# A change to a kernel

A Trainium2 kernel in raw Bass. Each change is traced through the code before it is run; then its result is given, and at the end why.

## The inputs

From the reference program:

~~~python
D_MODEL = 1024
BATCH = 1
SEQ = 1024
DEPTH = 2
DEC_BATCH = 1
DEC_SEQ = 32
PAST_LEN = 512
CHUNK = 64
CONV_W = 4
A_HEADS = 8
A_DK = 128
A_DV = 128
A_QK = A_HEADS * A_DK
A_VW = A_HEADS * A_DV
A_CONV_CH = 2 * A_QK + A_VW
B_HEADS = 16
B_HD = 64
B_W = B_HEADS * B_HD
BAND_CHUNKS = 8
BAND_ROWS = BAND_CHUNKS * CHUNK
MAX_REL = 128
C_HEADS = 8
C_DK = 128
C_DV = 256
C_QK = C_HEADS * C_DK
C_VW = C_HEADS * C_DV
GATE_RANK = 16
GATE_TAU = 16.0
GLA_BLOCK = 16
MEM_LEN = 256
M_HEADS = 4
M_HD = 128
M_W = M_HEADS * M_HD
EPS = 1e-6
L0_SPLITS = (A_CONV_CH, A_HEADS, A_HEADS, A_VW, B_W, B_W, B_W, B_W)
L1_SPLITS = (C_QK, C_QK, C_VW, GATE_RANK, C_VW)
L0_IN = sum(L0_SPLITS)
L1_IN = sum(L1_SPLITS)
kernel_name = 'hybrid_streaming_encoder_step'
~~~

The reference program's inputs, by name, type and shape:

~~~text
x_prompt: float32 [1, 1024, 1024]
x_sample: float32 [1, 32, 1024]
mem_prompt: float32 [1, 256, 1024]
state_l0_gdn_conv: float32 [1, 3, 3072]
state_l0_gdn: float32 [1, 8, 128, 128]
cache_l0_band_k: float32 [1, 512, 16, 64]
cache_l0_band_v: float32 [1, 512, 16, 64]
cache_l0_mem_k: float32 [1, 256, 4, 128]
cache_l0_mem_v: float32 [1, 256, 4, 128]
state_l1_gla: float32 [1, 8, 128, 256]
cache_l1_mem_k: float32 [1, 256, 4, 128]
cache_l1_mem_v: float32 [1, 256, 4, 128]
l0_norm_g: float32 [1024]
l0_w_in: float32 [1024, 8208]
l0_conv_w: float32 [4, 3072]
l0_a_log: float32 [8]
l0_dt_bias: float32 [8]
l0_a_onorm_g: float32 [128]
l0_b_q_g: float32 [64]
l0_b_k_g: float32 [64]
l0_b_rel_bias: float32 [16, 257]
l0_w_out: float32 [2048, 1024]
l0_mnorm_g: float32 [1024]
l0_mem_norm_g: float32 [1024]
l0_w_mkv: float32 [1024, 1024]
l0_mk_g: float32 [128]
l0_w_mq: float32 [1024, 1024]
l0_mq_g: float32 [128]
l0_w_mo: float32 [512, 1024]
l1_norm_g: float32 [1024]
l1_w_in: float32 [1024, 6160]
l1_w_gate_up: float32 [16, 1024]
l1_gate_bias: float32 [1024]
l1_c_onorm_g: float32 [256]
l1_w_out: float32 [2048, 1024]
l1_mnorm_g: float32 [1024]
l1_mem_norm_g: float32 [1024]
l1_w_mkv: float32 [1024, 1024]
l1_mk_g: float32 [128]
l1_w_mq: float32 [1024, 1024]
l1_mq_g: float32 [128]
l1_w_mo: float32 [512, 1024]
~~~

## The kernel

This version passes the check below. Parts that the changes do not touch are left out, as marked.

~~~python
import math
from contextlib import ExitStack
import concourse.bass as bass
from concourse import mybir
F32 = mybir.dt.float32
ACT = mybir.ActivationFunctionType
ALU = mybir.AluOpType
AX = mybir.AxisListType
ds = bass.ds
D = 1024
KD = D // 128
NP, NS = 1024, 32
NTOK = NP + NS
TILES = 9
PAD = TILES * 128
CHUNK = 64
NCH = NP // CHUNK
# ... lines 18 to 23 left out
def wait(eng, sem, value):
    if not isinstance(value, int) or value > 0:
        eng.wait_ge(sem, value)
def semaphores(nc, ctx, prefix):
    made = []
    def sem(name):
        made.append(nc.alloc_semaphore(name=prefix + name))
        return made[-1]
# ... lines 32 to 39 left out
    for buf, src, loaded in loads:
        sp.dma_start(buf, src).then_inc(loaded, 16)
def over_tiles(eng, first, second, behind=True):
# ... lines 43 to 55 left out
MEM, M_H, M_D = 256, 4, 128
def turn_input(nc, ident, ones, eps, x_in, xT, gain, hT, ahead):
    with ExitStack() as ctx:
        def sb(n, shape):
            return ctx.enter_context(nc.sbuf_tensor("turn_" + n, shape, F32))
        sem = semaphores(nc, ctx, "turn_")
# ... lines 62 to 72 left out
        BY_DVE = (2, 5)
# ... lines 74 to 76 left out
        with nc.Block() as block:
            @block.sync
            def _(sp):
                for t in range(TILES):
                    src = x_in[1] if t == TILES - 1 else x_in[0][128 * t:128 * t + 128, :]
# ... lines 82 to 165 left out
def gdn(nc, ident, ones, eps, hT, W, w_ld, w_in, conv_w, conv_state, a_log, dt_bias, onorm_g, state_in,
        gate_rows, o_dram, conv_p, conv_s, state_p, state_s, mem, mem_layers, mem_T, xT, xT_dram, OF, S3, ahead):
    with ExitStack() as ctx:
        def sb(name, shape):
            return ctx.enter_context(nc.sbuf_tensor("gdn_" + name, shape, F32))
        sem = semaphores(nc, ctx, "gdn_")
# ... lines 172 to 181 left out
        U = sb("U", [128, 3, 3 + NP + 3 + CHUNK])
# ... lines 183 to 185 left out
        zs = xT[:, 7, 0:NTOK]
# ... lines 187 to 205 left out
        S, Sn = S3[:, 0:2, :], S3[:, 2, :]
# ... lines 207 to 215 left out
        pj = ctx.enter_context(nc.psum_tensor("gdn_pj", [128, 2, 512], F32))
        P3 = ctx.enter_context(nc.psum_tensor("gdn_P3", [128, 3, 512], F32))
# ... lines 218 to 242 left out
        proj_done, proj_out = sem("proj_done"), sem("proj_out")
# ... lines 244 to 255 left out
        su_done, s_ok, o_done, o_add, o_sq = sem("su_done"), sem("s_ok"), sem("o_done"), sem("o_add"), sem("o_sq")
# ... lines 257 to 263 left out
        FILL_NEXT = {"turn": 8, "k": 4, "q": 4, "qk": 3, "v": 3, "level": 3, "chain": 2, "ws": 2, "su": 1}
        FILL_LAST = {"turn": 4, "k": 4, "q": 4, "qk": 3, "v": 3, "level": 2, "chain": 2, "ws": 2, "su": 0}
# ... lines 266 to 291 left out
        with nc.Block() as block:
# ... lines 293 to 401 left out
            def _(pe):
# ... lines 403 to 440 left out
                def head(h, more, before):
                    steps = project(h + 1) if more else mem_steps()
                    FILL = FILL_NEXT if more else FILL_LAST
# ... lines 444 to 560 left out
                first = project(0)
# ... lines 562 to 606 left out
            def _(act):
                def proj_copy(n, m):
                    j, (c0, w) = ORDER[m // 3], JOBS[m % 3]
                    act.wait_ge(proj_done, n * 12 + m + 1)
                    if j == 3:
                        wait(act, silu_z, n * 1)
                        dst = zraw[:, c0:c0 + w]
                    else:
# ... lines 615 to 619 left out
                        dst = U[:, j, 3 + c0:3 + c0 + w]
                        if c0 + w > NP:
                            w = NP - c0
                            act.activation(dst[:, 0:w], pj[:, m % 2, 0:w], ACT.Copy)
                            dst = U[:, j, 6 + NP:6 + NTOK]
# ... lines 625 to 639 left out
                def head(h, more, before):
                    ends = PROJ_ENDS if more else MEM_ENDS
                    left = list(range(len(ends)))
                    FILL = FILL_NEXT if more else FILL_LAST
                    steps_at = places(FILL)
                    def jobs(steps):
                        while left and ends[left[0]] <= steps:
                            if more:
                                proj_copy(h + 1, left.pop(0))
                            else:
                                mem_copy(left.pop(0))
# ... lines 651 to 783 left out
            def _(dve):
# ... lines 785 to 801 left out
                def head(h, more, before):
# ... lines 803 to 894 left out
                    for c in range(N):
                        t, a, P, _ = chunk(c)
                        src = S[:, c % 2, :] if c < NCH else Ss[:, :]
                        dst = S[:, (c + 1) % 2, :] if c < NCH else Sn[:, :]
# ... lines 899 to 930 left out
                def step(ins):
# ... lines 932 to 972 left out
            def _(pool):
# ... lines 974 to 1009 left out
                def conv_values(n, steps):
                    w = NP + 3 + CHUNK
                    for i in steps:
# ... lines 1013 to 1019 left out
                        if i == 0 or i % 2:
                            dst = tap if i else conv[:, 2, :]
# ... lines 1022 to 1080 left out
PAIRS = B_H // 2
REL = 128
BAND = 9 * CHUNK
UNITS = NCH + 1
# ... lines 1085 to 1089 left out
def band(nc, ident, ones, eps, hT, W, w_ld, w_in, q_g, k_g, rel_bias, cache_k, cache_v, bias_rows,
# ... lines 1091 to 1093 left out
    with ExitStack() as ctx:
        def sb(n, shape):
            return ctx.enter_context(nc.sbuf_tensor("band_" + n, shape, F32))
        sem = semaphores(nc, ctx, "band_")
# ... lines 1098 to 1106 left out
        sqs, rss = sb("sqs", [128, 2, NS]), sb("rss", [128, 2, NS])
        Qz = [sb(f"Qz{p}", [128, UNITS, 2, 64]) for p in range(2)]
        KN = [sb(f"KN{p}", [128, NTOK]) for p in range(2)]
        VT = [sb(f"VT{p}", [128, TILES, 128]) for p in range(2)]
        VC = [sb(f"VC{p}", [128, 4, 128]) for p in range(2)]
        CK = [sb(f"CK{p}", [128, 512]) for p in range(2)]
        vraw = sb("vraw", [128, PAD])
        zs = [sb(f"zs{p}", [128, NTOK]) for p in range(2)]
        ckr = sb("ckr", [128, 4, 128])
        KO = sb("KO", [128, 5, 128])
        stage = sb("stage", [128, BAND])
        bias = [sb(f"bias{p}", [128, BAND]) for p in range(2)]
        NS_ = sb("NS", [128, 2, BAND])
# ... lines 1120 to 1125 left out
        OF = sb("OF", [128, NTOK])
# ... lines 1127 to 1133 left out
        pj = ctx.enter_context(nc.psum_tensor("band_pj", [128, 2, 512], F32))
        SC = [ctx.enter_context(nc.psum_tensor(f"band_SC{p}", [128, 2, 512], F32)) for p in range(2)]
        PT = ctx.enter_context(nc.psum_tensor("band_PT", [128, 512], F32))
        PX = ctx.enter_context(nc.psum_tensor("band_PX", [128, 4, 128], F32))
        rel_ld, g_ld, ck_ld, vc_ld, b_ld = sem("rel_ld"), sem("g_ld"), sem("ck_ld"), sem("vc_ld"), sem("b_ld")
        vec_ok, rows_st, cleared, consts = sem("vec_ok"), sem("rows_st"), sem("cleared"), sem("consts")
# ... lines 1140 to 1146 stand in the diff
        eo_ld, x_ld, x_st = [[sem("eo_ld0"), sem("eo_ld0b")], [sem("eo_ld1")], [sem("eo_ld2")]], [sem("x_ld0"), sem("x_ld1")], [sem("x_st0"), sem("x_st1")]
        e_done, e_add = sem("e_done"), sem("e_add")
        def features(c, k):
# ... lines 1150 to 1156 left out
            return [(name, (x, u)) for name in FAST]
        STREAM = (products(0, 0) + [("ck", 0)] + products(0, 1) + [("n", 0), ("n", 1)] + products(1, 0) + [("n", 2), ("n", 3), ("n", 4)]
                  + products(1, 1) + [("ko", 0), ("ko", 1), ("vt", 0), ("vt", 1), ("vt", 2)])
# ... lines 1160 to 1166 stand in the diff
        T_FIRST = [{"P5": 2, "P6": 3, "P7": 1, "P4": 4}, {"P5": 6, "P6": 8, "P7": 5, "P4": 9}]
        def evicted(eng, n, m):
            if m < 0:
                m += J
                n = n - 1
                if isinstance(n, int) and n < 0:
                    return
            if m in BY_DVE:
                eng.wait_ge(dve_out, n * JD + BY_DVE.index(m) + 1)
            else:
                eng.wait_ge(act_out, n * JA + BY_ACT.index(m) + 1)
        def last_of(x, u, n, eng):
            eng.wait_ge(act_out, n * JA + BY_ACT.index(place["P4", (x, u)]) + 1)
            eng.wait_ge(dve_out, n * JD + BY_DVE.index(place["P2", (x, u)]) + 1)
# ... lines 1181 to 1184 left out
            return W[:, BAND_SLOT[a], :, :], W[:, BAND_SLOT[b], :, :]
        def pair_loaded(eng, n, x):
            for j in ((0, 1), (2, 3))[x]:
# ... lines 1188 to 1194 stand in the diff
            return 512 + NS if u == NCH else min(64 * (u + 1), BAND)
        def halves(u):
            n = keys(u)
# ... lines 1198 to 1207 left out
        with nc.Block() as block:
            @block.sync
            def _(sp):
# ... lines 1211 to 1216 left out
                def load_bias(n):
                    for e in range(2):
                        src = bass.AP(tensor=bias_rows.tensor, offset=n * (2 * 768) + e * 768 + 65, ap=[[1, 64], [1, BAND]])
                        sp.dma_start(stage[64 * e:64 * e + 64, :], src).then_inc(b_ld, 16)
                def follow(n, p, more):
                    sp.wait_ge(proj_done, n * J + place["P4", (0, 1)] + 1)
                    for j in (0, 1):
                        if more:
                            load_w(n + 1, j)
                        elif more is False:
                            early_w(sp, W, early_ld, w_out, j, BAND_SLOT[j])
                    if more:
                        sp.wait_ge(bias_ok, n + 1)
                        load_bias(n + 1)
                        load_keys(n + 1)
                    sp.wait_ge(proj_done, n * J + place["P4", (1, 1)] + 1)
                    if more is False:
# ... lines 1234 to 1239 left out
                            sp.dma_start(o_parts[c - 1], early_rows[:, 0:H_A - 1, c0:c0 + w]).then_inc(eo_ld[c][0], 16)
                        sp.wait_ge(normed, PAIRS * NORMS)
                        for i in range(2):
                            early_x(sp, x_dram, x_stage, x_ld, i)
                def follow_values(n, p, more):
                    evicted(sp, n, place["ko", 1])
                    cols = ds(n * 128, 128)
                    sp.dma_start(k_p[:, cols].rearrange("(m p) d -> p m d", p=128), KO[:, 0:4, :]).then_inc(st_k, 16)
                    sp.dma_start(k_s[:, cols], KO[0:NS, 4, :]).then_inc(st_k, 16)
                    evicted(sp, n, J - 1)
                    if more:
                        for j in (2, 3):
                            load_w(n + 1, j)
                    sp.dma_start(v_p[:, cols].rearrange("(m p) d -> p m d", p=128), VT[p][:, 4:8, :]).then_inc(st_v, 16)
                    sp.dma_start(v_s[:, cols], VT[p][0:NS, 8, :]).then_inc(st_v, 16)
# ... lines 1255 to 1265 left out
                for x, g in enumerate((q_g, k_g)):
# ... lines 1267 to 1276 left out
                sp.dma_start(state_s[H_A - 1:H_A, :, :].rearrange("o d v -> d (o v)"), S3[:, 2, :]).then_inc(st_last, 16)
                sp.dma_start(o_dram[128 * H_A - 128:128 * H_A, :], o_last[:, 0:NTOK]).then_inc(st_last, 16)
                follow(0, 0, True)
                follow_values(0, 0, True)
                pair(0, 0, True, True)
                with sp.Fori(0, 2) as i:
                    pair(i * 2 + 1, 1, True, True)
                    pair(i * 2 + 2, 0, True, True)
                pair(5, 1, True, True)
                early_o(sp, o_dram, o_first, eo_ld[0][0], 0, 0, FIRST_K)
                pair(6, 0, False, False)
# ... lines 1288 to 1295 left out
                sp.wait_ge(st_k, PAIRS * 32)
                sp.wait_ge(st_v, PAIRS * 32)
                sp.wait_ge(st_last, 48)
            @block.tensor
            def _(pe):
                def stream(n, p):
                    for m, (kind, i) in enumerate(STREAM):
                        out = pj[:, (p * J + m) % 2, :]
                        evicted(pe, n, m - 2)
                        if kind in FAST:
                            x, u = i
                            A1, A2 = pair_weights(x)
                            if u == 0:
                                if kind == "P1":
                                    pair_loaded(pe, n, x)
                                elif kind in FAST_SUMS:
# ... lines 1312 to 1314 left out
                            yield from fast_product(pe, out, lambda name, k: fast_left(A1, A2, S4, name, k),
                                                    lambda name, k, c0, w: fast_right(hT, TX, name, k, c0, w),
                                                    UNITS_OF[u], kind, proj_done)
                        elif kind == "n":
                            pe.wait_ge(sq_ok, n * NORMS + i + 1)
                            if i == 4:
                                pe.matmul(out[:, 0:2 * NS], pair_ones[:, :], sqs[:, :, :].rearrange("p x n -> p (x n)"),
                                          start=True, stop=True).then_inc(proj_done, 1)
                            else:
                                pe.matmul(out, pair_ones[:, :], sq[:, i % 2, :], start=True, stop=True).then_inc(proj_done, 1)
                            yield
                        elif kind == "ko":
# ... lines 1327 to 1332 left out
                            mm.then_inc(proj_done, 1)
                            yield
                        elif kind == "ck":
# ... lines 1336 to 1338 left out
                            mm.then_inc(proj_done, 1)
                            yield
                        else:
# ... lines 1342 to 1346 left out
                            mm.then_inc(proj_done, 1)
                            yield
                def pair(n, p, more):
# ... lines 1350 to 1356 left out
                    def scores(u):
# ... lines 1358 to 1360 left out
                        elif u >= 2:
# ... lines 1362 to 1365 left out
                        if u == NCH:
                            evicted(pe, n, place["ck", 0])
                            pe.matmul(out[:, 0, 0:w], q, CK[p][:, 0:w], start=True, stop=True)
                            pe.matmul(out[:, 1, 0:512 - w], q, CK[p][:, w:512], start=True, stop=True)
                            mm = pe.matmul(out[:, 1, 512 - w:512 - w + NS], q, KN[p][:, NP:NTOK], start=True, stop=True)
# ... lines 1371 to 1375 left out
                    def turn(u):
                        pe.wait_ge(p_ok, n * UNITS + u + 1)
                        wait(pe, et_a, n * UNITS + u)
                        for b in range(blocks(u)):
                            if b == 4:
                                pe.wait_ge(of_ok, n * UNITS + u - 1)
                            dst = PT[:, 128 * b:128 * b + 128] if b < 4 else PX[:, 0, :]
                            mm = pe.transpose(dst, E[:, u % 2, 128 * b:128 * b + 128], ident[:, :])
                        mm.then_inc(et_done, 1)
                    def values(u):
                        pe.wait_ge(et_a, n * UNITS + u + 1)
                        if u + 1 < UNITS and blocks(u + 1) == 5:
                            pe.wait_ge(et_d, n * fifth(UNITS) + fifth(u + 2))
                        elif blocks(u) == 5:
                            pe.wait_ge(et_d, n * fifth(UNITS) + fifth(u + 1))
                        if u == 0:
                            evicted(pe, n, J - 1)
                        wait(pe, of_ok, n * UNITS + u)
                        if u == NCH:
                            pe.wait_ge(vc_ld, n * 16 + 16)
                        first = max(0, (u - 8) // 2)
                        for b in range(blocks(u)):
                            if u == NCH:
                                v = VC[p][:, b, :] if b < 4 else VT[p][:, TILES - 1, :]
                            else:
                                v = VT[p][:, first + b, :]
                            mm = pe.matmul(PX[:, 1, :], v, ET[:, u % 2, 128 * b:128 * b + 128],
                                           start=b == 0, stop=b == blocks(u) - 1)
                        mm.then_inc(o_done, 1)
                    for u in range(2):
                        scores(u)
                        fill((FIRST if more else FIRST_LAST)[u])
# ... lines 1408 to 1419 left out
                for m, _ in enumerate(stream(0, 0)):
                    if m + 1 == ends[place["P4", (0, 1)]]:
# ... lines 1422 to 1428 left out
            def _(act):
                def square(n, i):
                    u = i // 2
                    if i == 4:
                        wait(act, proj_done, (n - 1) * J + place["n", 4] + 1)
# ... lines 1434 to 1438 left out
                    if u:
                        act.wait_ge(proj_done, n * J + place["n", x] + 1)
                    else:
                        wait(act, proj_done, (n - 1) * J + place["n", x + 2] + 1)
                    act.activation(sq[:, x, :].rearrange("p (h c) -> p h c", h=2), both_halves(raw[:, x, :], 256 * u),
                                   ACT.Square).then_inc(sq_ok, 1)
                def take(n, p, m):
                    kind, i = STREAM[m]
                    src = pj[:, (p * J + m) % 2, :]
                    act.wait_ge(proj_done, n * J + m + 1)
                    if kind in FAST:
                        x, u = i
                        if u == 0 and kind == "P1":
                            if x:
                                wait(act, of_ok, (n - 1) * UNITS)
                                wait(act, z_ok, n * 1)
                            else:
                                wait(act, normed, n * NORMS)
                        act.activation(fast_place(target(p, x), UNITS_OF[u], kind), src[:, 0:fast_width(UNITS_OF[u], kind)],
                                       ACT.Copy).then_inc(act_out, 1)
# ... lines 1459 to 1461 left out
                        elif (kind, i) == ("P6", (1, 0)):
                            for s in (2, 3, 4):
                                square(n, s)
                    elif kind == "n":
                        if i == 4:
                            wait(act, normed, n * NORMS)
                            dst, ln = rss[:, :, :].rearrange("p x n -> p (x n)"), src[:, 0:2 * NS]
                        else:
                            wait(act, normed, n * NORMS + (i - 1 if i > 1 else i - 2))
                            dst, ln = rs[:, i % 2, :], src
                        act.activation(dst, ln, ACT.Ln, scale=1.0 / B_D, bias=eps[:, 0:1]).then_inc(act_out, 1)
                        if i in (1, 4):
                            for s in range(0 if i == 1 else 2, i + 1):
                                act.wait_ge(act_out, n * JA + BY_ACT.index(place["n", s]) + 1)
# ... lines 1476 to 1485 stand in the diff
                    else:
                        if i == 0:
                            wait(act, o_done, (n - 1) * UNITS)
                            wait(act, st_v, (n - 1) * 32)
                        t0, t1 = 4 * i, min(4 * i + 4, TILES)
                        act.activation(VT[p][:, t0:t1, :], src[:, 0:128 * (t1 - t0)].rearrange("p (t n) -> p t n", n=128),
                                       ACT.Copy).then_inc(act_out, 1)
                def root(n, s):
                    if s == 4:
                        for x in range(2):
                            mm = act.activation(rss[:, x, :], rss[:, x, :], ACT.Exp, scale=-0.5, bias=lnb[:, 0:1] if x == 0 else 0.0)
                        mm.then_inc(rs_ok, 1)
# ... lines 1498 to 1510 stand in the diff
                        while left and ends[left[0]] <= steps:
                            take(n + 1, 1 - p, left.pop(0))
                    def soften(u):
# ... lines 1514 to 1517 left out
                        elif u == 0:
                            wait(act, et_done, n * UNITS)
                            wait(act, ri_ok, n * UNITS)
                        act.activation(E[:, u % 2, a:a + keys(u)], NS_[:, u % 2, 0:keys(u)], ACT.Exp, scale=-1.0,
                                       bias=nm[:, u:u + 1], accum_out=rsum[:, u:u + 1]).then_inc(e_ok, 1)
                    def copy_turned(u):
                        act.wait_ge(et_done, n * UNITS + u + 1)
                        if u >= 2:
                            act.wait_ge(o_done, n * UNITS + u - 1)
                        elif u == 0:
# ... lines 1528 to 1542 stand in the diff
                    jobs(1000)
                act.preload_act_table_set("natural_log_exp_and_others")
                for m in BY_ACT:
                    if m == place["n", 0]:
# ... lines 1547 to 1554 left out
            def _(dve):
                def combine(n, x, i):
# ... lines 1557 to 1559 left out
                    if x:
                        dve.wait_ge(proj_done, n * J + place[FAST_SUMS[i], (0, 1)] + 1)
                    else:
# ... lines 1563 to 1573 stand in the diff
                            combine(*following, i)
                def normalise(n, p, s):
                    u, x = s // 2, s % 2
# ... lines 1577 to 1579 left out
                    if s == 4:
                        for e in range(2):
                            P = slice(64 * e, 64 * e + 64)
                            dve.scalar_tensor_tensor(Qz[p][P, NCH, e, 0:NS], raw[P, 0, NP:NTOK], g2[P, 0:1], rss[P, 0, :], ALU.mult, ALU.mult)
                        dve.scalar_tensor_tensor(KN[p][:, NP:NTOK], raw[:, 1, NP:NTOK], g2[:, 1:2], rss[:, 1, :],
                                                 ALU.mult, ALU.mult).then_inc(normed, 1)
                    elif x:
# ... lines 1587 to 1597 left out
                DVE_JOBS = sorted([(ends[m], m) for m in BY_DVE] + [(ends[place["n", 1 if s < 2 else 4]] + 1 + s % 2, J + s) for s in range(NORMS)])
                def job(n, p, m, again):
                    if m < J:
                        add(n, p, m, again)
                    else:
                        normalise(n, p, m - J)
                def pair(n, p, more, again=True):
                    left = list(DVE_JOBS) if more else []
                    def jobs(steps):
                        while left and left[0][0] <= steps:
                            job(n + 1, 1 - p, left.pop(0)[1], again)
                    def negate(u):
                        dve.wait_ge(s_done, n * UNITS + u + 1)
                        if u == 0:
                            dve.wait_ge(bias_ok, n + 1)
# ... lines 1613 to 1621 left out
                    def weigh(u):
# ... lines 1623 to 1625 left out
                        elif u == 9:
                            dve.wait_ge(et_done, n * UNITS + 8)
                            dve.memset(E[:, 1, 0:64], 0.0)
                        elif u == NCH:
                            dve.wait_ge(et_done, n * UNITS + 15)
                            dve.memset(E[:, 0, 512 + NS:BAND], 0.0)
                        a = left_of(u)
                        dve.wait_ge(e_ok, n * UNITS + u + 1)
                        dve.reciprocal(rinv[:, u:u + 1], rsum[:, u:u + 1]).then_inc(ri_ok, 1)
# ... lines 1635 to 1637 left out
                    def copy_fifth(u):
                        dve.wait_ge(et_done, n * UNITS + u + 1)
                        dve.wait_ge(o_done, n * UNITS + u - 1)
                        dve.tensor_copy(ET[:, u % 2, 512:640], PX[:, 0, :]).then_inc(et_d, 1)
                    def gate(u):
                        w = NS if u == NCH else 64
                        dve.wait_ge(o_done, n * UNITS + u + 1)
                        dst = OF if more else hT[:, PAIRS - 1, 0:NTOK]
                        if u == 0:
                            dve.wait_ge(z_ok, n + 1)
                            if more:
                                wait(dve, st_o, n * 16)
                            else:
                                dve.wait_ge(proj_done, PAIRS * J)
                        for e in range(2):
                            P = slice(64 * e, 64 * e + 64)
                            mm = dve.tensor_tensor(dst[P, 64 * u:64 * u + w], PX[P, 1, 64 * e:64 * e + w],
                                                   zs[p][P, 64 * u:64 * u + w], ALU.mult)
                        mm.then_inc(of_ok, 1)
                    late = [] if more else list(range(len(EARLY)))
                    def adds(steps):
# ... lines 1659 to 1666 stand in the diff
                        if u < UNITS and blocks(u) == 5:
                            copy_fifth(u)
                        if u + 1 < UNITS:
                            weigh(u + 1)
# ... lines 1671 to 1699 stand in the diff
                        combine(0, 0, 3)
                    else:
                        dve.tensor_copy(TX[:, 0, :, SPLIT:WIDE], TX[:, 1, :, SPLIT:WIDE]).then_inc(t_made, 1)
                    dve.wait_ge(t_made, turn + 3)
                    dve.tensor_tensor(TX[:, 2, :, c0:c1], hT[:, 4:8, c0:c1], TX[:, 0, :, c0:c1], ALU.subtract).then_inc(t_made, 1)
                    turn += 4
                dve.memset(vraw[:, NTOK:PAD], 0.0).then_inc(padded, 1)
                dve.memset(lnb[:, :], -0.5 * math.log(B_D))
                dve.memset(E[:, 0, BAND:640], 0.0)
                dve.wait_ge(rel_ld, 16)
                dve.tensor_copy(vec[:, 2 * REL:768], rel[:, 2 * REL:2 * REL + 1].broadcast_to([B_H, 768 - 2 * REL])).then_inc(vec_ok, 1)
                dve.tensor_copy(vec[:, 0:2 * REL], rel[:, 0:2 * REL]).then_inc(vec_ok, 1)
# ... lines 1712 to 1717 stand in the diff
                        dve.wait_ge(padded, 3)
                    job(0, 0, m, True)
                pair(0, 0, True)
# ... lines 1721 to 1727 left out
            def _(pool):
# ... lines 1729 to 1733 left out
                def turn_bias(n, p):
                    pool.wait_ge(b_ld, n * 32 + 32)
                    wait(pool, ns_ok, (n - 1) * UNITS)
                    pool.tensor_tensor(bias[p][:, :], stage[:, ::-1], ones[:, 0:1].broadcast_to([128, BAND]),
                                       ALU.mult).then_inc(bias_ok, 1)
                pool.wait_ge(consts, 2)
                turn_bias(0, 0)
                turn_bias(1, 1)
                with pool.Fori(0, 3) as i:
                    turn_bias(i * 2 + 2, 0)
                    turn_bias(i * 2 + 3, 1)
H_C, DV_C, RANK, TAU = 8, 256, 16, 16.0
MID = CHUNK // 2 - 1
SPLIT = 512
WIDE = NTOK - SPLIT
UNITS_OF = [(0, 256, 256), (256, 256, WIDE - 256)]
# ... lines 1750 to 1752 left out
FAST_ENDS = {name: FAST_K * (i + 1) for i, name in enumerate(FAST)}
FAST_ACT = ("P1", "P5", "P6", "P4")
FAST_DVE = ("P3", "P7", "P2")
# ... lines 1756 to 1759 left out
def fast_width(unit, name):
    return unit[1] if name in ("P1", "P2", "P4") else unit[2]
def fast_product(pe, bank, left, right, unit, name, done):
    w = fast_width(unit, name)
# ... lines 1764 to 1769 left out
def fast_place(out, unit, name):
    f, c = {"P1": (0, 0), "P5": (1, SPLIT), "P6": (0, SPLIT), "P4": (1, 0), "P3": (0, SPLIT), "P7": (1, SPLIT), "P2": (0, 0)}[name]
    c += unit[0]
    return out(f)[:, c:c + fast_width(unit, name)]
def fast_steps(pe, pj, left, right, unit, g, copied, added, done, operands):
    for name in FAST:
# ... lines 1776 to 1778 left out
        elif name == "P5":
            wait(pe, copied, g * 4)
        elif name in ("P6", "P3", "P7"):
# ... lines 1782 to 1785 left out
def fast_copy(act, pj, out, unit, g, name, done, copied):
    act.wait_ge(done, g * 7 + FAST.index(name) + 1)
    act.activation(fast_place(out, unit, name), pj[:, fast_bank(unit, name), 0:fast_width(unit, name)], ACT.Copy).then_inc(copied, 1)
def fast_add(dve, pj, out, unit, g, name, done, copied, added):
    dve.wait_ge(done, g * 7 + FAST.index(name) + 1)
    dve.wait_ge(copied, g * 4 + {"P3": 3, "P7": 2, "P2": 1}[name])
    dst = fast_place(out, unit, name)
    dve.tensor_tensor(dst, dst, pj[:, fast_bank(unit, name), 0:fast_width(unit, name)], ALU.add).then_inc(added, 1)
# ... lines 1794 to 1811 left out
def fast_tokens(dve, hT, TX, last_use, made):
    n = SPLIT
    dve.tensor_tensor(TX[:, 1, :, :], hT[:, 4:8, n:NTOK], hT[:, 0:4, n:NTOK], ALU.subtract).then_inc(made, 1)
    dve.wait_ge(made, 1)
    dve.tensor_tensor(TX[:, 0, :, 0:n], TX[:, 1, :, 0:n], hT[:, 0:4, 0:n], ALU.add).then_inc(made, 1)
    dve.tensor_copy(TX[:, 0, :, n:WIDE], TX[:, 1, :, n:WIDE]).then_inc(made, 1)
    dve.wait_ge(made, 2)
    dve.tensor_tensor(TX[:, 2, :, 0:n], hT[:, 4:8, 0:n], TX[:, 0, :, 0:n], ALU.subtract).then_inc(made, 1)
    dve.wait_ge(*last_use)
    dve.tensor_tensor(hT[:, 0:4, n:2 * n], hT[:, 0:4, n:2 * n], hT[:, 0:4, 0:n], ALU.subtract).then_inc(made, 1)
def fast_weights(dve, A1, A2, S4, i, made, q):
    if i == 0:
        dve.tensor_tensor(S4[:, 0, :, :], A2[:, 0:4, :], A2[:, 4:8, :], ALU.add).then_inc(made, 1)
    elif i == 1:
        dve.wait_ge(made, q * 4 + 1)
        dve.tensor_tensor(S4[:, 1, :, :], S4[:, 0, :, :], A1[:, 0:4, :], ALU.subtract).then_inc(made, 1)
# ... lines 1828 to 1832 left out
GLA_SLOT = {"q": 0, "k": 1, "z0": 2, "z1": 3}
GLA_FIRST = {"q": 0, "k": 1024, "z0": 4112, "z1": 4112 + 128}
# ... lines 1835 to 1839 left out
def gla_weights(W, w_ld, w_in):
    w_cols = w_in.rearrange("(k p) n -> p k n", p=128)
    first = gla_first(W)
# ... lines 1843 to 1845 left out
def gla(nc, ident, ones, eps, hT, W, w_ld, w_in, w_up, gate_bias, onorm_g, state_in, o_dram, state_p, state_s,
# ... lines 1847 to 1849 left out
    with ExitStack() as ctx:
        def sb(n, shape):
            return ctx.enter_context(nc.sbuf_tensor("gla_" + n, shape, F32))
        sem = semaphores(nc, ctx, "gla_")
# ... lines 1854 to 1864 left out
        zs = sb("zs", [128, 2, NTOK])
# ... lines 1866 to 1879 left out
        S = sb("S", [128, 2, DV_C])
# ... lines 1881 to 1886 left out
        OF = sb("OF", [128, 2, NTOK])
# ... lines 1888 to 1890 left out
        pj = ctx.enter_context(nc.psum_tensor("gla_pj", [128, 2, 512], F32))
# ... lines 1892 to 1902 left out
        first_half, first_done, first_out, padded, picked, z_ok, v_turn, v_ok = (sem("first_half"), sem("first_done"), sem("first_out"), sem("padded"), sem("picked"),
                                                                    sem("z_ok"), sem("v_turn"), sem("v_ok"))
# ... lines 1905 to 1910 left out
        p_done, s_ok, o_done, o_sq, o_out = (sem("p_done"), sem("s_ok"), sem("o_done"), sem("o_sq"), sem("o_out"))
        o_rs, o_nrm, ot_done, o_fin, st_p, st_s, st_o = (sem("o_rs"), sem("o_nrm"), sem("ot_done"), sem("o_fin"), sem("st_p"),
                                                        sem("st_s"), sem("st_o"))
        PAIR = ("v", "z", "qk")
        SLOT, FIRST = GLA_SLOT, GLA_FIRST
# ... lines 1916 to 1938 left out
        def weights(n, p):
# ... lines 1940 to 1942 left out
            first = isinstance(n, int) and n == 0 and PAIR[p] == "z"
# ... lines 1944 to 1957 left out
        with nc.Block() as block:
# ... lines 1959 to 2032 left out
            def _(pe):
# ... lines 2034 to 2078 left out
                def head(h, more, turned=True):
# ... lines 2080 to 2136 left out
                    for t in range(TILES):
# ... lines 2138 to 2152 left out
                        if t:
# ... lines 2154 to 2159 left out
                            src = S[:, t % 2, :] if t < TILES - 1 else Ss[:, :]
# ... lines 2161 to 2186 left out
            def _(act):
# ... lines 2188 to 2206 left out
                def head(h, more, turned=True):
# ... lines 2208 to 2210 left out
                    def jobs(steps):
                        while left and left[0][0] <= steps:
                            take(h + 1, *left.pop(0)[1:])
# ... lines 2214 to 2259 left out
                    for t in range(TILES):
# ... lines 2261 to 2272 left out
                        if t % 3 == 2:
                            g = t // 3
                            act.wait_ge(o_sq, h * TILES + t + 1)
                            act.activation(rs[:, 3 * g:3 * g + 3], so[:, 3 * g:3 * g + 3], ACT.Ln, scale=1.0 / DV_C,
                                           bias=eps[:, 0:1]).then_inc(o_rs, 1)
# ... lines 2278 to 2303 left out
            def _(dve):
# ... lines 2305 to 2320 left out
                def head(h, more, last_projected=False):
# ... lines 2322 to 2324 left out
                    def jobs(steps):
                        while left and left[0][0] <= steps:
                            p, u, name = left.pop(0)[1:]
                            take(h + 1, p, u, name, p < 2 or not last_projected)
                        while late and 8 * (late[0] + 1) <= steps:
                            early_add(dve, late.pop(0), pj, x_stage, x_ld, e_done, e_add)
# ... lines 2331 to 2379 left out
                    def gate(g):
# ... lines 2381 to 2385 left out
                        dst = OF if more else hT[:, 6:8, 0:NTOK]
# ... lines 2387 to 2478 left out
def early_o(sp, o_dram, o_early, o_ld, c, k0=0, k1=8):
# ... lines 2480 to 2498 left out
def early_steps(pe, pj, free, features, o_ld, W, order, w_ld, added, done, first=8):
# ... lines 2500 to 2523 left out
def finish_layer(nc, l, ident, ones, eps, hT, Wb, late_ld, rest_ld, w_out, w_mq, w_mo, mnorm_g, mq_g, o_dram,
# ... lines 2525 to 2527 left out
    with ExitStack() as ctx:
        def sb(n, shape):
            return ctx.enter_context(nc.sbuf_tensor(f"fin{l}_{n}", shape, F32))
        sem = semaphores(nc, ctx, f"fin{l}_")
# ... lines 2532 to 2546 left out
        ps = ctx.enter_context(nc.psum_tensor(f"fin{l}_ps", [128, 8, 512], F32))
# ... lines 2548 to 2579 left out
        o_done, o_ok, z_done, z_out, z_ok, gated = (sem("o_done"), sem("o_ok"), sem("z_done"), sem("z_out"), sem("z_ok"),
# ... lines 2581 to 2593 left out
        FIRST, FILL = (4, 4), (3, 3, 2)
        PER = sum(FILL)
        STREAM = [("z", c, h) for c in range(3) for h in range(M_H)]
# ... lines 2597 to 2609 left out
        with nc.Block() as block:
            @block.sync
            def _(sp):
# ... lines 2613 to 2659 left out
                else:
                    for t in range(TILES):
                        sp.wait_ge(y_a, t + 1)
                        sp.wait_ge(y_d, t + 1)
                        dst = y_out[1] if t == TILES - 1 else y_out[0][128 * t:128 * t + 128, :]
# ... lines 2665 to 2667 left out
            def _(pe):
# ... lines 2669 to 2695 left out
                for n in range(2, KD):
# ... lines 2697 to 2702 left out
                    for c, (c0, w) in enumerate(PARTS):
                        pe.wait_ge(x_new, TILES_.index((n - 2, c)) + 1)
                        for i, (k, weights) in enumerate(tiles):
                            if n == 4 and c == 0 and k < 8:
                                pe.wait_ge(o_ld[k], 16)
                            src = oT[:, k, :] if k < 8 else hT[:, k - 8, :]
# ... lines 2709 to 2860 left out
            def _(act):
                act.preload_act_table_set("natural_log_exp_and_others")
                def square(i):
# ... lines 2864 to 2869 left out
                    dst = sq[:, a % 2, 0:w] if n else acc[:, part_of(c)]
# ... lines 2871 to 2943 left out
                def jobs(steps):
                    while left and ends[left[0]] <= steps:
                        take(left.pop(0))
# ... lines 2947 to 3043 left out
                def jobs(steps):
                    while left and ends[left[0]] <= steps:
                        take(left.pop(0))
# ... lines 3047 to 3108 left out
def hybrid_streaming_encoder_step(nc, x_prompt, x_sample, mem_prompt, state_l0_gdn_conv, state_l0_gdn,
# ... lines 3110 to 3128 left out
    with ExitStack() as ctx:
        ident = ctx.enter_context(nc.sbuf_tensor("ident", [128, 128], F32))
        hT = ctx.enter_context(nc.sbuf_tensor("hT", [128, KD, PAD], F32))
        ones = ctx.enter_context(nc.sbuf_tensor("ones", [128, 128], F32))
        eps = ctx.enter_context(nc.sbuf_tensor("eps", [128, 1], F32))
        sem = semaphores(nc, ctx, "w_")
# ... lines 3135 to 3140 left out
        with nc.sbuf_tensor("o_last", [128, PAD], F32) as o_last, nc.sbuf_tensor("S3", [128, 3, 128], F32) as S3:
            with nc.sbuf_tensor("x_kept", [128, KD, PAD], F32) as x_kept:
# ... lines 3143 to 3180 left out
    outs = [nc.dram_tensor(f"out_{i}_dram", shape, _mybir.dt.from_np(_np.dtype("float32")), kind="ExternalOutput").ap()
            for i, shape in enumerate(_OUTS)]
# ... lines 3183 to 3185 left out
~~~

## The check

Each version is built for the chip and then run in the instruction-level simulator with its race detector on. The run must end, and the outputs must be finite and agree with the reference within bounds. A version can fail by a data race, a semaphore race, a deadlock, NaN or inf, wrong values, a read of memory that it has not written, or a refusal by the build. The simulator fills memory that was never written with NaN and refuses most reads of bytes that still belong to an earlier tile. The race detector takes semaphore waits and drains, with what follows from them, as order. Queue order serves between TensorE's matmuls and transposes, except in the row-tile case below; on another engine it does not order a compute instruction's write after an earlier compute instruction's read, whatever the distance. It also counts as data races, when nothing orders them, two engines on one PSUM bank and 32-partition quadrant, reads included; two matmuls from different row tiles of one tiling mode into one bank and quadrant; and two Pool instructions in which different Q7 cores both read or both write the same 16 partitions, the cores being counted from each operand's start partition. A wait on an engine's compute instruction covers its earlier compute instructions. Most reads of SBUF or PSUM bytes last written under another tensor's name are refused, padding included.

## Change 1, to the kernel above

~~~diff
--- before.py
+++ after.py
@@ -1140,7 +1140,7 @@
         proj_done, act_out, dve_out, sq_ok, ln_ok, rs_ok, normed = (sem("proj_done"), sem("act_out"), sem("dve_out"), sem("sq_ok"),
                                                                     sem("ln_ok"), sem("rs_ok"), sem("normed"))
         t_made, w_made, padded = sem("t_made"), sem("w_made"), sem("padded")
-        z_exp, z_inv, z_ok, bias_ok = sem("z_exp"), sem("z_inv"), sem("z_ok"), sem("bias_ok")
+        z_act, z_log, z_ok, bias_ok = sem("z_act"), sem("z_log"), sem("z_ok"), sem("bias_ok")
         s_done, ns_ok, e_ok, ri_ok, p_ok = sem("s_done"), sem("ns_ok"), sem("e_ok"), sem("ri_ok"), sem("p_ok")
         et_done, et_a, et_d, o_done, of_ok = sem("et_done"), sem("et_a"), sem("et_d"), sem("o_done"), sem("of_ok")
         st_k, st_v, st_o, st_last = sem("st_k"), sem("st_v"), sem("st_o"), sem("st_last")
@@ -1160,7 +1160,7 @@
         J = len(STREAM)
         place = {job: m for m, job in enumerate(STREAM)}
         ends = [sum(FAST_K if kind in FAST else 1 for kind, _ in STREAM[:m + 1]) for m in range(J)]
-        BY_DVE = [m for m, (kind, _) in enumerate(STREAM) if kind in FAST_DVE]
+        BY_DVE = [m for m, job in enumerate(STREAM) if job[0] in FAST_DVE or job in (("ko", 0), ("vt", 1))]
         BY_ACT = [m for m in range(J) if m not in BY_DVE]
         JD, JA = len(BY_DVE), len(BY_ACT)
         NORMS = 5
@@ -1188,7 +1188,7 @@
                 wait(eng, w_ld[j], n * 16 + 16)
         def target(p, x):
             return lambda f: (raw[:, f, :] if x == 0 else (zs[p], vraw)[f])
-        FIRST, FILL, FIRST_LAST, FILL_LAST = (6, 6), (2, 2, 2), (3, 3), (2, 2, 1)
+        FIRST, FILL, FIRST_LAST, FILL_LAST = (7, 8), (2, 2, 2), (3, 3), (2, 2, 1)
         def steps_at(u, first=FIRST, fill=FILL):
             return sum(first) + sum(fill) * u
         def keys(u):
@@ -1476,10 +1476,7 @@
                                 root(n, s)
                     elif kind == "ko":
                         wait(act, st_k, n * 32)
-                        if i == 0:
-                            act.activation(KO[:, 0:4, :], src.rearrange("p (m d) -> p m d", m=4), ACT.Copy).then_inc(act_out, 1)
-                        else:
-                            act.activation(KO[0:NS, 4, :], src[0:NS, 0:128], ACT.Copy).then_inc(act_out, 1)
+                        act.activation(KO[0:NS, 4, :], src[0:NS, 0:128], ACT.Copy).then_inc(act_out, 1)
                     elif kind == "ck":
                         wait(act, s_done, (n - 1) * UNITS)
                         act.activation(CK[p][:, :], src, ACT.Copy).then_inc(act_out, 1)
@@ -1498,13 +1495,21 @@
                     else:
                         act.activation(rs[:, s % 2, :], rs[:, s % 2, :], ACT.Exp, scale=-0.5,
                                        bias=lnb[:, 0:1] if s % 2 == 0 else 0.0).then_inc(rs_ok, 1)
-                def open_gate(n, p):
-                    last_of(1, 1, n, act)
-                    act.wait_ge(proj_done, n * J + J)
-                    act.activation(vraw[:, 0:NTOK], zs[p][:, :], ACT.Exp, scale=-1.0).then_inc(z_exp, 1)
-                def add_one(n):
-                    act.wait_ge(z_exp, n * 2 + 1)
-                    act.activation(vraw[:, 0:NTOK], vraw[:, 0:NTOK], ACT.Identity, bias=ones[:, 0:1]).then_inc(z_exp, 1)
+                def sigmoid(n, p, step):
+                    z, s = zs[p][:, :], vraw[:, 0:NTOK]
+                    if step == 0:
+                        last_of(1, 1, n, act)
+                        act.wait_ge(proj_done, n * J + J)
+                        act.activation(s, z, ACT.Abs).then_inc(z_act, 1)
+                        return
+                    act.wait_ge(z_act, n * 4 + step)
+                    if step == 1:
+                        act.activation(s, s, ACT.Exp, scale=-1.0).then_inc(z_act, 1)
+                    elif step == 2:
+                        act.activation(s, s, ACT.Ln, bias=1.0).then_inc(z_act, 1)
+                    else:
+                        act.wait_ge(z_log, n + 1)
+                        act.activation(s, s, ACT.Exp).then_inc(z_act, 1)
                 def pair(n, p, more):
                     left = list(BY_ACT) if more else []
                     def jobs(steps):
@@ -1528,15 +1533,17 @@
                             wait(act, o_done, n * UNITS)
                         w = 128 * min(blocks(u), 4)
                         act.activation(ET[:, u % 2, 0:w], PT[:, 0:w], ACT.Copy).then_inc(et_a, 1)
+                    sigmoid(n, p, 0)
                     soften(0)
+                    sigmoid(n, p, 1)
                     jobs(FIRST[0])
                     soften(1)
-                    open_gate(n, p)
+                    sigmoid(n, p, 2)
                     for u in range(UNITS):
                         jobs(steps_at(u))
                         copy_turned(u)
                         if u == 0:
-                            add_one(n)
+                            sigmoid(n, p, 3)
                         jobs(steps_at(u) + FILL[0])
                         if u + 2 < UNITS:
                             soften(u + 2)
@@ -1563,11 +1570,22 @@
                         wait(dve, proj_done, (n - 1) * J + place[FAST_SUMS[i], (1, 1)] + 1)
                     fast_weights(dve, A1, A2, S4, i, w_made, n * 2 + x)
                 def add(n, p, m, again):
-                    kind, (x, u) = STREAM[m]
+                    kind, i = STREAM[m]
+                    src = pj[:, (p * J + m) % 2, :]
                     dve.wait_ge(proj_done, n * J + m + 1)
+                    if kind == "ko":
+                        wait(dve, st_k, n * 32)
+                        dve.tensor_copy(KO[:, 0:4, :], src.rearrange("p (m d) -> p m d", m=4)).then_inc(dve_out, 1)
+                        return
+                    if kind == "vt":
+                        wait(dve, o_done, (n - 1) * UNITS)
+                        wait(dve, st_v, (n - 1) * 32)
+                        dve.tensor_copy(VT[p][:, 4 * i:4 * i + 4, :], src.rearrange("p (t n) -> p t n", n=128)).then_inc(dve_out, 1)
+                        return
+                    x, u = i
                     evicted(dve, n, place[{"P3": "P6", "P7": "P5", "P2": "P1"}[kind], (x, u)])
                     dst = fast_place(target(p, x), UNITS_OF[u], kind)
-                    dve.tensor_tensor(dst, dst, pj[:, (p * J + m) % 2, 0:fast_width(UNITS_OF[u], kind)], ALU.add).then_inc(dve_out, 1)
+                    dve.tensor_tensor(dst, dst, src[:, 0:fast_width(UNITS_OF[u], kind)], ALU.add).then_inc(dve_out, 1)
                     if u and (again or x == 0):
                         following = (n, 1) if x == 0 else (n + 1, 0)
                         for i in {"P3": (), "P7": (0, 1), "P2": (2, 3)}[kind]:
@@ -1659,8 +1677,11 @@
                         while late and 8 * (late[0] + 1) <= steps:
                             early_add(dve, late.pop(0), pj, x_stage, x_ld, e_done, e_add)
                     negate(0)
+                    jobs(FIRST[0])
                     negate(1)
                     weigh(0)
+                    dve.wait_ge(z_act, n * 4 + 3)
+                    dve.scalar_tensor_tensor(vraw[:, 0:NTOK], zs[p][:, :], 0.0, vraw[:, 0:NTOK], ALU.min, ALU.subtract).then_inc(z_log, 1)
                     for u in range(UNITS + 1):
                         adds(steps_at(u, FIRST_LAST, FILL_LAST))
                         jobs(steps_at(u))
@@ -1671,29 +1692,33 @@
                         jobs(steps_at(u) + FILL[0])
                         if u + 2 < UNITS:
                             negate(u + 2)
-                        if u == 0:
-                            dve.wait_ge(z_exp, n * 2 + 2)
-                            dve.reciprocal(vraw[:, 0:NTOK], vraw[:, 0:NTOK]).then_inc(z_inv, 1)
-                        elif u == 1:
-                            dve.wait_ge(z_inv, n + 1)
+                        if u == 1:
+                            dve.wait_ge(z_act, n * 4 + 4)
                             dve.tensor_tensor(zs[p][:, :], zs[p][:, :], vraw[:, 0:NTOK], ALU.mult).then_inc(z_ok, 1)
                         jobs(steps_at(u) + FILL[0] + FILL[1])
                         if u:
                             gate(u - 1)
                     jobs(1000)
                     adds(1000)
+                first = [m for _, m in DVE_JOBS if m < J and STREAM[m][1] == (0, 0)]
                 combine(0, 0, 0)
                 turn = 0
                 for u in range(2):
+                    if u:
+                        job(0, 0, first[0], True)
                     c0, c1 = 256 * u, 256 * u + 256
                     wide = slice(c0, WIDE if u else c1)
                     dve.tensor_tensor(TX[:, 1, :, wide], hT[:, 4:8, SPLIT + wide.start:SPLIT + wide.stop],
                                       hT[:, 0:4, SPLIT + wide.start:SPLIT + wide.stop], ALU.subtract).then_inc(t_made, 1)
                     dve.wait_ge(t_made, turn + 1)
+                    if u:
+                        job(0, 0, first[1], True)
                     dve.tensor_tensor(hT[:, 0:4, SPLIT + c0:SPLIT + c1], hT[:, 0:4, SPLIT + c0:SPLIT + c1], hT[:, 0:4, c0:c1],
                                       ALU.subtract).then_inc(t_made, 1)
                     if u == 0:
                         combine(0, 0, 1)
+                    else:
+                        job(0, 0, first[2], True)
                     dve.tensor_tensor(TX[:, 0, :, c0:c1], TX[:, 1, :, c0:c1], hT[:, 0:4, c0:c1], ALU.add).then_inc(t_made, 1)
                     if u == 0:
                         combine(0, 0, 2)
@@ -1712,6 +1737,8 @@
                 dve.wait_ge(g_ld, 64)
                 dve.memset(tick[:, :], 0.0).then_inc(consts, 1)
                 for _, m in DVE_JOBS:
+                    if m in first:
+                        continue
                     if m == J:
                         for p in range(2):
                             dve.memset(Qz[p][:, :, :, :], 0.0).then_inc(padded, 1)
~~~

### Trace

1. The hunks, in order.
 - `z_exp, z_inv` become `z_act, z_log`.
 - `BY_DVE` gains `("ko", 0)` and `("vt", 1)`. `BY_ACT`, `JD` and `JA` follow.
 - `FIRST` goes from (6, 6) to (7, 8), which moves `steps_at`.
 - ACT `take` loses the write of `KO[:, 0:4, :]`.
 - `open_gate`/`add_one` become `sigmoid` steps 0 to 3 on `vraw` and `zs[p]`. ACT `pair` places them.
 - DVE `add` gains copies from `pj` into `KO[:, 0:4, :]` and `VT[p][:, 4:8, :]`.
 - DVE `pair` gains `jobs(FIRST[0])` and a `scalar_tensor_tensor`, and loses the reciprocal.
 - The start-up loop runs the three DVE adds of unit (0, 0) early, and the later loop skips them.

2. Sigmoid arithmetic. Step 0 gives |z|, step 1 gives exp(-|z|), and step 2 gives ln(1 + exp(-|z|)). DVE forms min(z, 0) minus that, which is log sigmoid(z), and step 3 exponentiates it. The result is the sigmoid, bounded by 1, and `zs*vraw` is the same gate as before. `bias=1.0` is a constant. The Trainium skill lets bias be an immediate or a per-partition pointer, and puts abs among the fillers of every table set, so Exp, Ln and Abs share the preloaded set. The DVE operands are all SBUF starting at partition 0, which is legal.

3. `z_act` counts. For n=0, the steps increment to 1, 2, 3 and 4. Steps 1, 2 and 3 wait for 1, 2 and 3, DVE waits for 3 before `z_log`, ACT step 3 waits for `z_log` 1, and DVE waits for 4 before the multiply. For n=7 the values are 29 to 32 and `z_log` is 8. Only ACT increments `z_act` and only DVE increments `z_log`.

4. Can the new waits form a cycle? ACT order: step 0, soften(0), step 1, jobs(7), soften(1), step 2. DVE order: negate(0), jobs(7), negate(1), weigh(0), wait for `z_act` 4n+3. PE order: scores(0), fill 7, scores(1), fill 8. soften(1) needs negate(1), which needs scores(1), which needs the fill of 7. That fill needs the eviction of the preceding pair's last two banks, done in the preceding `jobs(1000)`. ACT then reaches step 2 without DVE going further. Step 3 needs `z_log`, issued right after weigh(0). No cycle closes here.

5. Reuse of `vraw`. Step 0 waits for `last_of(1, 1, n, act)` and `proj_done` n*J+J, so the adds and the PE turns of `vraw` are over. The next pair's writes begin after `wait(act, z_ok, n * 1)` at P1 of (1, 0). That closes it.

6. Early adds at start-up. `first` holds the three DVE products of (0, 0). Before `job(0, 0, first[0], True)` all four u=0 increments of `t_made` have been issued, and `T_FIRST[0]` asks for at most 4. The combines 0 to 3 of pair 0 are in the u == 0 branches. The adds keep stream order, so the `dve_out` numbers match `BY_DVE.index`. With u == 0 no following combine runs. The targets are in `raw`, away from the memsets of `vraw` and `Qz`. PE's own wait lines 1312 to 1314 are left out; the printed table gives no cycle.

7. DVE order around `ko`. The stream ends with `products(1, 1)`, then ko 0, ko 1, vt 0, vt 1, vt 2. Normalisations 2, 3 and 4 are keyed at `ends[place["n", 4]]` plus 1 or 2, before most of `products(1, 1)` and well before ko 0. The ko 0 copy therefore does not stand in front of the normalisation that fills `KN`. No deadlock.

8. Who reads `KO[:, 0:4, :]`? SP in `follow_values`: `evicted(sp, n, place["ko", 1])`, then the DMA `k_p[...] <- KO[:, 0:4, :]`. ko 1 is at m = J-4 and is still in `BY_ACT`, so `evicted` takes its else branch and waits only for `act_out`. Before the change ko 0 was also an ACT copy, an earlier one, and that wait covered it. Now ko 0 (m = J-5) is written by DVE: `dve.tensor_copy(KO[:, 0:4, :], ...).then_inc(dve_out, 1)`.

9. Does any chain imply the DVE copy anyway? ACT's ko 1 waits for `st_k` and `proj_done` n*J+J-3. PE before ko 1 does `evicted(pe, n, m - 2)`, which is m = J-6, the last product of (1, 1). The eviction of ko 0 is first demanded at vt 0, m = J-3, which comes after ko 1. SP's earlier `proj_done` waits in `follow` stop at P4 of (1, 1). In the n=0 call, `follow(0, 0, True)` then `follow_values(0, 0, True)`, nothing printed supplies `dve_out` for ko 0. PE's lines 1327 to 1332 are left out; a wait there on ko 0's own eviction is not shown. The DMA read and the DVE write are unordered. In timing terms, PE's ko 1 can finish and ACT can copy 128 columns while DVE is still copying 512.

10. The same for values. `evicted(sp, n, J - 1)` waits for vt 2 on `act_out`. PE's vt 2 waits for vt 0, m = J-3, not for vt 1. Next is the DMA of `VT[p][:, 4:8, :]`, written by DVE as vt 1. It is a second unordered pair of accesses.

11. PE's own read of `VT` tiles 4 to 7. `values(0)` uses tile 0, written by ACT. Tiles 4 onwards come at later u, after `wait(pe, of_ok, n * UNITS + u)`. `gate` increments `of_ok` on DVE, and it follows vt 1 in that queue. This side closes; only SP was left behind.

12. Write-after-read for the new copies. ko 0 has `wait(dve, st_k, n * 32)`. vt 1 has `o_done` (n-1)*UNITS and `st_v` (n-1)*32, the same as ACT's. `pj` banks still alternate by m with the eviction of m-2. Those close.

13. Weighing. Deadlock, arithmetic and build suspicions close on the printed lines. The store of `KO[:, 0:4, :]` is met first, at n=0, and the store of `VT[p][:, 4:8, :]` follows. Both wait on ACT's counter for bytes that DVE now writes. The missing order does not depend on timing, so the race detector should report a data race between DVE's copy and SP's DMA. An unwritten read of `KO` at n=0 is possible only if the DMA actually runs first, and ranks below it.

Verdict before the run: it fails with a data race (chance of passing: 6 in 100).

### Result

The version failed with a data race.

~~~text
RaceCondition: Single-core race (core 0)
READ(band_KO) without proper synchronization with prior op WRITE(band_KO) which is DVE instruction #1163, but this READ is only synchronized with DVE instructions through #1160. The current op is SDMA packets on HWDGE queue of SP (qSPDynamicHW) engines 0,1,2,3,4,5,6,7,8,9,10,11,12,13,14,15 (#193 on engine 0).
Prior Instruction I-10897 : DVE TensorCopy wait:S[band_proj_done]>=35 out=[dt.float32@band_KO_set:[[640, 128], [1, 512]]] in=[dt.float32@band_pj_set:[[1024, 128], [1, 512]]]  update:S[band_dve_out]++1
Current Instruction I-5067 :  SP DMACopy wait:S[band_act_out]>=23 out=[dt.float32@out_4_dram_set:[[1024, 128], [131072, 4], [1, 128]]] in=[dt.float32@band_KO_set:[[640, 128], [128, 4], [1, 128]]] queue=qSPDynamicHW mode=Copy oob_is_err=True cce_op=AluOpType.bypass single_packet=False ant_dge_precooked=True  update:S[band_st_k]+=16
~~~

## Trying a fix

Steps 8 and 10 found it. DVE #1163 (`proj_done` >= 35) is ko 0; SP's DMA waits only `act_out` >= 23, ko 1, which covers DVE through #1160. SP must also await `dve_out` for ko 0 and, before its value store, for vt 1.

~~~diff
--- before.py
+++ after.py
@@ -1243,4 +1243,5 @@
                             early_x(sp, x_dram, x_stage, x_ld, i)
                 def follow_values(n, p, more):
+                    evicted(sp, n, place["ko", 0])
                     evicted(sp, n, place["ko", 1])
                     cols = ds(n * 128, 128)
@@ -1251,4 +1252,5 @@
                         for j in (2, 3):
                             load_w(n + 1, j)
+                    evicted(sp, n, place["vt", 1])
                     sp.dma_start(v_p[:, cols].rearrange("(m p) d -> p m d", p=128), VT[p][:, 4:8, :]).then_inc(st_v, 16)
                     sp.dma_start(v_s[:, cols], VT[p][0:NS, 8, :]).then_inc(st_v, 16)
~~~

With `JD` = 14, `evicted` makes SP wait for `dve_out` n*14+13 before the key store and n*14+14 before the value store. Neither DVE copy needs a DMA that SP issues behind the new wait, since their `st_k` and `st_v` counts belong to earlier pairs, so no cycle appears. The remaining risk is a fault later in the run, in the new sigmoid or the loop passes, which this early stop hid; the printed lines show none. Chance of passing: 87 in 100.

The patched version passed the check.

The pass confirms that the two added waits clear the reported race and bring no deadlock. It does not prove the value-store wait alone, and the patched version was not run on a chip. The patch cures the fault. Both copies stay on DVE; SP gives up only the freedom to issue the key store and the value store, and what it issues behind each, before the DVE copy that each one reads is done. The printed lines show no further place to mend.

## Why change 1 failed

The deciding rule comes from the check's text and the code: a wait on one engine's counter covers another engine's write only where a chain of waits leads back to that write. Before the change both `KO` copies were ACT instructions, so the wait for the later one covered the earlier one. A chip can be harmed too. The Trainium skill's architecture page calls the engines independent processors, ordered only by semaphores, so the DMA may store old bytes to `k_p`. Whether it does in practice was not run.

The trace in hindsight. Step 8 decided it, with step 9 ruling out an indirect chain; both hold. Step 6 slips on one detail: `combine(0, 0, 0)` stands before the loop, and only combines 1 to 3 are in the u == 0 branches; its conclusion does not change. The first run settles step 9's doubt about the left-out PE lines: no ordering on ko 0 reached SP through them. The patched version keeps the start-up code, and its pass settles step 6's deadlock doubt. Step 10's second fault, the store of `VT[p][:, 4:8, :]`, was reported by no run, but the code shows it, and the patched version waits for vt 1 there. The patched version leaves PE's waits as they were, and its pass agrees with step 11 that PE's reads of `VT` were already ordered.

To carry over. When one of several copies into a buffer moves to another engine, list every consumer that waited on that copy or on a later one of the old engine, DMA stores included. Check that each is now also ordered after the new engine's copy, by a wait on its counter or by a chain of waits.
